# A change to a kernel

A Trainium2 kernel in raw Bass. Each change is traced through the code before it is run; then its result is given, and at the end why.

## The inputs

From the reference program:

~~~python
D_MODEL = 1024
BATCH = 1
SEQ = 128
DEPTH = 2
DEC_BATCH = 1
DEC_SEQ = 512
PAST_LEN = 128
GRID_W = 64
HEAD_DIM = 64
N_Q_HEADS = 8
N_KV_HEADS = 2
Q_PER_KV = N_Q_HEADS // N_KV_HEADS
ATTN_W = N_Q_HEADS * HEAD_DIM
KV_W = N_KV_HEADS * HEAD_DIM
WINDOW = 128
BLOCK = 128
ATTN_SCALE = 0.125
ROPE_THETA = 10000.0
NEG = -1e30
RWKV_HEADS = 4
RWKV_W = RWKV_HEADS * HEAD_DIM
DECAY_RANK = 64
ICLR_RANK = 64
GATE_RANK = 128
SHIFT_WIDTH = 3
DECAY_SCALE = 0.6065306597126334
GN_EPS = 64e-5
RWKV_IN_W = 3 * RWKV_W + GATE_RANK + 2 * DECAY_RANK + 2 * ICLR_RANK
RWKV_SPLITS = (RWKV_W, 2 * RWKV_W, 3 * RWKV_W, 3 * RWKV_W + GATE_RANK,
               3 * RWKV_W + GATE_RANK + 2 * DECAY_RANK)
FNET_GROUPS = 4
FNET_W = FNET_GROUPS * HEAD_DIM
MIX_W = ATTN_W + RWKV_W + FNET_W
IN_W = ATTN_W + 2 * KV_W + RWKV_IN_W + FNET_W
IN_SPLITS = (ATTN_W, ATTN_W + KV_W, ATTN_W + 2 * KV_W, ATTN_W + 2 * KV_W + RWKV_IN_W)
D_FF = -(-8 * D_MODEL // (3 * 256)) * 256
RMS_EPS = 1e-6
~~~

The reference program's inputs, by name, type and shape:

~~~text
x_prompt: float32 [1, 128, 1024]
x_sample: float32 [1, 512, 1024]
cache_k: float32 [1, 2, 128, 2, 64]
cache_v: float32 [1, 2, 128, 2, 64]
state_rwkv: float32 [1, 2, 2, 4, 64, 64]
c: float32 [1, 1024]
c_ctx: float32 [1024]
w_ada: float32 [2, 1024, 6144]
b_ada: float32 [2, 6144]
norm_mix_g: float32 [2, 1024]
norm_ffn_g: float32 [2, 1024]
w_in: float32 [2, 1024, 2176]
w_out: float32 [2, 1024, 1024]
attn_sink: float32 [2, 8]
rwkv_shift_w: float32 [2, 3, 1152]
rwkv_w0: float32 [2, 2, 256]
rwkv_w_up: float32 [2, 2, 64, 256]
rwkv_a0: float32 [2, 2, 256]
rwkv_a_up: float32 [2, 2, 64, 256]
rwkv_g_up: float32 [2, 128, 256]
rwkv_k_k: float32 [2, 256]
rwkv_k_a: float32 [2, 256]
rwkv_r_k: float32 [2, 4, 64]
rwkv_ln_g: float32 [2, 256]
rwkv_ln_b: float32 [2, 256]
ffn_w_in: float32 [2, 1024, 5632]
ffn_w_out: float32 [2, 2816, 1024]
norm_final_g: float32 [1024]
~~~

## The kernel

This version passes the check below. Parts that the changes do not touch are left out, as marked.

~~~python
import math
import numpy as np
import concourse.bass as bass
from concourse import mybir
from contextlib import ExitStack
D = 1024
NC_ = 128
NL = 512
T = NL + NC_
DEPTH = 2
KT = D // 128
DFF = 2816
# ... lines 13 to 63 left out
def ready_counts():
    tot, out = [0] * SLOTS, []
    for i, (_, kind, _) in enumerate(CHUNKS):
# ... lines 67 to 82 left out
UNITS = split_units()
NUNIT = len(UNITS)
UNIT_OF = {x[0]: n for n, x in enumerate(UNITS)}
NPROJ = UNIT_OF[("out", 0)]
FFN0 = UNIT_OF[("gate", 0)]
# ... lines 88 to 179 left out
    def __init__(self, sem, per_layer, primed=0):
        self.sem, self.per, self.made, self.primed = sem, per_layer, 0, primed
# ... lines 182 to 184 left out
    def upto(self, l, n):
        assert l * self.per + n + self.primed > 0
        return l * self.per + n + self.primed
# ... lines 188 to 193 left out
        self.eng, self.sem, self.n = eng, sem, 0
# ... lines 195 to 198 left out
def build(nc, I, O):
# ... lines 200 to 204 left out
    MUL, ADD, SUB, MAX = ALU.mult, ALU.add, ALU.subtract, ALU.max
    ctx = ExitStack()
    with ctx:
# ... lines 208 to 210 left out
        def sig(name, per, primed=0):
            s = Signal(ctx.enter_context(nc.semaphore(name)), per, primed)
            signals[name] = s
            return s
# ... lines 215 to 269 left out
        with ExitStack() as part:
            def sbp(name, shape):
                return part.enter_context(nc.sbuf_tensor(name, shape, f32r))
# ... lines 273 to 342 left out
        Z = mix[:, PB:PB + 1536].rearrange("p (a t) -> p a t", a=3)
        cx_table = mixv(24714, 256)
        chan_table, cos_table = mixv(22664, 512), mixv(23176, 2 * (NH + 1))
        sin_table = mixv(23690, 2 * (NH - 1))
        sums_at = (dft_rows[:, 0:2 * T].rearrange("p (a t) -> p a t", a=2), CC)
        rate_at = (uf, S2)
        mid_at = (mixv(24970, 2 * NCH).rearrange("p (d c) -> p d c", d=2), mid[:, :, :])
        end_at = (mixv(24970 + 2 * NCH, 2 * NCH).rearrange("p (d c) -> p d c", d=2), end[:, :, :])
        turned_in = mix[:, 24200:24200 + 2 * NH].rearrange("p (a t) -> p a t", a=2)
        RAW_W = 516
        Pm = mix[:, PB:PB + 6 * RAW_W].rearrange("p (m g t) -> p m g t", m=3, g=2)
        PT = mix[:, PB + 6 * RAW_W:PB + 6 * RAW_W + 4096].rearrange("p (m c g t) -> p m c g t", m=4, c=4, g=2)
        dg = mix[:, PB + 6 * RAW_W + 4096:PB + 6 * RAW_W + 4608].rearrange("p (m g t) -> p m g t", m=2, g=2)
        inv_row = mixv(PB + 6 * RAW_W + 4608, 256).rearrange("p (m t) -> p m t", m=2)
        stout = ush[0:64, 7, 0:512].rearrange("p (h a t) -> p h a t", h=2, a=2)
        h1 = rows(S2_AT, 8)
        sq = ush[:, 4:6, :]
        a1 = ush[:, 7:9, :]
        row_of_out = (qt[:, 0, :], qt[:, 1, :], qt[:, 2, :], qt[:, 3, :],
                      ush[:, 2, :], ush[:, 3, :], uf[:, 0, :], uf[:, 1, :])
        rate = (KK, KK1)
        rate_sq = (e01[:, 0, :], rot)
        bon = (late[:, 2696:2696 + T], BN1[:, :])
        vraw = raw[:, 1, 0:T]
        bonus_row = (ush[:, 0, :], BN1[:, :])
        row_of = ((h, 0, 2, 4, 6), (h1, 0, 2, 6, 4))
        xin = mix[:, 0:5 * D].rearrange("p (a t) -> p a t", a=5)
        crow = mix[0:16, 5 * D:5 * D + 128]
        xo = mix[:, 3840:3840 + 5 * D].rearrange("p (a t) -> p a t", a=5)
        grow = mix[:, 3840 + 5 * D:3840 + 6 * D]
        PS = ctx.enter_context(nc.psum_tensor("PS", [128, 8, 512], f32))
        ps = [PS[:, i, :] for i in range(8)]
        ld_const = sem("ld_const")
        ld_x = [sem(f"ld_x{t}") for t in range(5)]
        ld_tab = sem("ld_tab")
        ld_prow = [sem(f"ld_prow{l}") for l in range(DEPTH)]
        ld_par = sig("ld_par", 16 * 6)
        ld_rope = sig("ld_rope", 16)
        ld_dft = sig("ld_dft", 16 * 5)
        ld_state = [sig(f"ld_state{t}", 64) for t in range(2)]
        w_ready = [sem(f"w_ready{s}") for s in range(SLOTS)]
        side_ready = [sem(f"side_ready{s}") for s in range(len(SIDE))]
        side_at = [mixv(S2_AT, SLOT_W), mixv(22150, SLOT_W)]
        def chunk_at(key):
            return side_at[SIDE.index(key)] if key in SIDE else ring[:, CHUNK_AT[key] % SLOTS, :]
        def landed(e, key):
            if key in SIDE:
                e.wait_ge(side_ready[SIDE.index(key)], 16)
            else:
                e.wait_ge(w_ready[CHUNK_AT[key] % SLOTS], READY[CHUNK_AT[key]])
        wh_ready = sig("wh_ready", NUNIT)
        wl_ready = sig("wl_ready", NUNIT, primed=4)
        hl_ready = sig("hl_ready", 2 * KT)
        hid_split = sig("hid_split", FT)
        row_high, row_low = sig("row_high", KT), sig("row_low", KT)
        acc_ready = sig("acc_ready", NITEM)
        swap_ps, swap_read = sig("swap_ps", 5), sig("swap_read", 5)
        acc_free = [sig(f"acc_free{i}", NITEM // 2, primed=1) for i in range(2)]
        post_ready = sig("post_ready", len(POST))
        post_free = [sig(f"post_free{i}", len(POST) // 2) for i in range(2)]
        sq_ready = sig("sq_ready", 2 * KT)
        sq_used = sig("sq_used", 2 * (KT - 1))
        sq_pair = sig("sq_pair", 6)
        h_scaled = sig("h_scaled", 2 * KT)
        h_ready = sig("h_ready", 2 * KT)
        gain_ready = sig("gain_ready", 3)
        ada_done = sig("ada_done", 24)
        mrow_sb = sig("mrow_sb", 12)
        mcol_ps = sig("mcol_ps", 12)
        par_ready = sig("par_ready", 1, primed=1)
        conv_out = sig("conv_out", 9)
        pads_zero = sig("pads_zero", 1)
        rot_raw = sig("rot_raw", 5)
        rot_cos = sig("rot_cos", 5)
        rot_done = sig("rot_done", 5, primed=1)
        kv_stored = sig("kv_stored", 32)
        lora_in = sig("lora_in", 1)
        kk_raw = sig("kk_raw", 2)
        kk_sq = sig("kk_sq", 2)
        rk_raw, rk_prod = sig("rk_raw", 2), sig("rk_prod", 2)
        cum_ready = sig("cum_ready", 2)
        exps_ready = sig("exps_ready", 2)
        kk_inv = sig("kk_inv", 2)
        lo_read = sig("lo_read", 1)
        a0_ps, a0_taken = sig("a0_ps", 2), sig("a0_taken", 2)
        kk_ps, kk_root, kinv_ps, kinv_taken = (sig("kk_ps", 1), sig("kk_root", 2), sig("kinv_ps", 2),
                                               sig("kinv_taken", 2))
        ar_done = sig("ar_done", 2)
        scaled_ready = sig("scaled_ready", 2)
        s_ps, s_sb = sig("s_ps", NATT), sig("s_sb", 2 * NATT)
        nsink_ready = sig("nsink_ready", 1)
        p_exp = sig("p_exp", 2 * NATT)
        den_diag = sig("den_diag", NATT)
        pt_ps, pt_sb = sig("pt_ps", 2 * NATT), sig("pt_sb", 2 * NATT)
        pv_done = sig("pv_done", NATT)
        o_sb = sig("o_sb", NATT)
        mn_zero = sem("mn_zero")
        ctx_zero = sig("ctx_zero", 1)
        n2 = NPAIR
        s0_ps = sig("s0_ps", 4, primed=1)
        s0_sb = sig("s0_sb", 4)
        tok_ps, tok_sb = sig("tok_ps", n2), sig("tok_sb", n2)
        prod_ps, lp_sb, diag_sb, near_sb = (sig(x_, n2) for x_ in ("prod_ps", "lp_sb", "diag_sb", "near_sb"))
        left_ps, left_sb = sig("left_ps", 6 * n2), sig("left_sb", 6 * n2)
        right_ps, right_sb = sig("right_ps", 5 * n2), sig("right_sb", 5 * n2)
        unit_sb = sig("unit_sb", n2)
        ug_ps, ug_sb = sig("ug_ps", n2), sig("ug_sb", n2)
        qmn_ps, qmn_sb = sig("qmn_ps", n2), sig("qmn_sb", n2)
        nstep = sum(1 for g in GROUPS for s in chain_steps(g) if needs_state(s[5], s[2]))
        st_ps, st_sb = sig("st_ps", nstep), sig("st_sb", nstep)
        y_ps, y_sb = sig("y_ps", n2), sig("y_sb", n2)
        fin_ps, fin_sb, fin_st = sig("fin_ps", 1), sig("fin_sb", 1), sig("fin_st", 128)
        ysq_ready = sig("ysq_ready", 2)
        nsum_ready = sig("nsum_ready", 2)
        root_done = sig("root_done", 2)
        rms_inv = sig("rms_inv", 2)
        var_inv = sig("var_inv", 2)
        ft_done = sig("ft_done", 2)
        hid_sig = sig("hid_sig", NPLAIN)
        h_full = sig("h_full", KT)
        t_sum, t_high, t_split = sig("t_sum", 4), sig("t_high", 4), sig("t_split", 4)
        s_sum = sig("s_sum", 4 * NFAST)
        bh_ready, bl_ready = sig("bh_ready", 7 * NFAST), sig("bl_ready", 7 * NFAST)
        sp_done = sig("sp_done", 7 * NFAST)
        ps_copied = sig("ps_copied", 3 * NFAST)
        ps_taken = sig("ps_taken", 4 * NFAST)
        g_sig = sig("g_sig", 2 * NFAST)
        right_ready = sig("right_ready", NFAST)
        hid_high = sig("hid_high", NFAST)
        xT_ps, c_ready = sem("xT_ps"), sem("c_ready")
        xT_sb, sq_first = [[sem(f"{n_}{q_}") for q_ in range(2)] for n_ in ("xT_sb", "sq_first")]
        ld_grow, xo_ps, xo_sb, rcol_ps, rcol_sb = (sem(x_) for x_ in ("ld_grow", "xo_ps", "xo_sb", "rcol_ps", "rcol_sb"))
        y_dve, y_act, y_stored = sem("y_dve"), sem("y_act"), sem("y_stored")
        dve_own, pool_own = sem("dve_own"), sem("pool_own")
        def acc_item(name):
            i = ITEM_AT[name]
            return i, ps[i % 2], ps[2 + i % 2]
        def post_item(name):
            i = POST_AT[name]
            return i, ps[4 + 2 * (i % 2)], ps[5 + 2 * (i % 2)]
        def post_taken(e, l, name):
            i = POST_AT[name]
            e.wait_ge(post_free[i % 2].sem, post_free[i % 2].upto(l, i // 2 + 1))
        def taken(e, l, name):
            i = ITEM_AT[name]
            e.wait_ge(acc_free[i % 2].sem, acc_free[i % 2].upto(l, i // 2 + 1))
        def layer_before(e, l):
            for f in acc_free:
                e.wait_ge(f.sem, f.upto(l, 0))
        def unit_weights(l, u):
            _, ck, g, nk = UNITS[u]
            raw_w = chunk_at((l,) + ck)[:, 0:2 * nk * 128].rearrange("p (k c) -> p k c", k=nk)
            if u < 2:
                flat = h_lo[:, 4 * u:4 * u + 4, :].rearrange("p k t -> p (k t)")
                parts = [flat[:, nk * 128 * i:nk * 128 * (i + 1)].rearrange("p (k c) -> p k c", k=nk) for i in range(2)]
            elif u == NPROJ:
                parts = [rows_[:, 0:2, :].rearrange("p a t -> p (a t)")[:, 0:nk * 128].rearrange("p (k c) -> p k c", k=nk)
                         for rows_ in (row_lo[:, 13:15, :], in_lo[:, 4:6, :])]
            else:
                if u < NPROJ:
                    flat = (win0, win1)[u % 2].rearrange("p i c -> p (i c)")
                elif u == FFN0 + 2:
                    flat = wsplit
                elif u < FFN0 + 2 * NPLAIN:
                    flat = UNIT_AT[u % 2]
                else:
                    flat = F2_AT[(u - FFN0 - 2 * NPLAIN) % KT % 3]
                parts = [flat[:, nk * 128 * i:nk * 128 * (i + 1)].rearrange("p (k c) -> p k c", k=nk) for i in range(2)]
            return (l,) + ck, raw_w[:, :, 128 * g:128 * g + 128], parts[0], parts[1]
# ... lines 512 to 560 left out
        def _(e):
# ... lines 562 to 589 left out
            for n, (l, kind, i) in enumerate(CHUNKS):
# ... lines 591 to 599 left out
                if n >= SLOTS:
# ... lines 601 to 605 left out
                    else:
                        e.wait_ge(wl_ready.sem, wl_ready.upto(lo, LAST_UNIT[old] + 1))
# ... lines 608 to 653 left out
        def _(e):
# ... lines 655 to 663 left out
            for l in range(DEPTH):
                def weight_low(u):
                    _, raw_w, hi, lo = unit_weights(l, u)
                    e.wait_ge(wh_ready.sem, wh_ready.upto(l, u + 1))
                    nc.gpsimd.tensor_tensor(lo, raw_w, hi, SUB).then_inc(wl_ready(), 1)
                weight_low(0)
                weight_low(1)
                if l == 0:
                    e.dma_start(masks[:, :, :], I["t_masks"]).then_inc(ld_tab, 16)
                    e.dma_start(near[:, :, :, :], I["t_near"]).then_inc(ld_tab, 16)
                    e.dma_start(attmask[:, :], I["t_attmask"]).then_inc(ld_tab, 16)
                    e.dma_start(reset[:, :], I["t_reset"]).then_inc(ld_tab, 16)
                layer_before(e, l)
                nc.gpsimd.memset(raw[:, :, 0:1], 0.0)
                nc.gpsimd.memset(raw[:, :, 513:514], 0.0)
                nc.gpsimd.memset(raw[:, :, 642:643], 0.0).then_inc(pads_zero(), 1)
                def rate_raw(t):
                    e.wait_ge(conv_out.sem, conv_out.upto(l, 4))
                    nc.gpsimd.tensor_scalar(rate[t], ush[:, 2 + t, :], par[:, PR_KK + t:PR_KK + t + 1], None,
                                            MUL).then_inc(kk_raw(), 1)
                def bonus_raw(t):
                    nc.gpsimd.tensor_tensor(bon[t], ush[:, t, :], ush[:, 2 + t, :], MUL).then_inc(rk_raw(), 1)
                def bonus_weighted(t):
                    e.wait_ge(rk_raw.sem, rk_raw.upto(l, t + 1))
                    nc.gpsimd.tensor_scalar(bon[t], bon[t], par[:, PR_RK + t:PR_RK + t + 1], None,
                                            MUL).then_inc(rk_prod(), 1)
                between = {UNIT_OF[("rw", 7)]: (rate_raw, 0), UNIT_OF[("rw", 8)]: (rate_raw, 1),
                           UNIT_OF[("q", 0)]: (bonus_raw, 0), UNIT_OF[("q", 1)]: (bonus_raw, 1)}
                for u in range(2, UNIT_OF[("q", 2)]):
                    weight_low(u)
                    if u in between:
                        kind, t = between[u]
                        kind(t)
                e.wait_ge(ld_rope.sem, ld_rope.upto(l, 16))
                for r in range(5):
                    weight_low(UNIT_OF[("q", 2)] + r)
                    dst = qt[:, r, 0:NL] if r < 4 else kt[:, 0:NL]
                    e.wait_ge(rot_raw.sem, rot_raw.upto(l, r + 1))
                    nc.gpsimd.tensor_tensor(dst, raw[:, r % 2, 0:NL], rope[:, 0, :], MUL).then_inc(rot_cos(), 1)
                weight_low(NPROJ - 1)
                for t in range(2):
                    bonus_weighted(t)
                taken(e, l, ("kvT", 0))
                e.dma_start(O["new_k"][0, l].rearrange("s h d -> s (h d)"), kvout[:, :]).then_inc(kv_stored(16), 16)
                e.dma_start(O["new_v"][0, l].rearrange("s h d -> s (h d)"), vtok[:, 512:640]).then_inc(kv_stored(16), 16)
                def state_in(t):
                    e.wait_ge(s0_ps.sem, s0_ps.upto(l, 2 * t))
                    for d in range(2):
                        for g in range(2):
                            e.dma_start(s0in[0:64, d, 64 * g:64 * g + 64],
                                        I["state_rwkv"][0, l, d, 2 * t + g]).then_inc(ld_state[t](16), 16)
                def unit_diagonals(g):
                    for n, (p, ht, d, t) in enumerate(GROUPS[g]):
                        e.wait_ge(lp_sb.sem, lp_sb.upto(l, 4 * g + n + 1))
                        nc.gpsimd.tensor_tensor(E1D[p], LP[p][:, :, BA, :],
                                                eye64[:, :].unsqueeze(1).to_broadcast([128, 2, 64]), ADD).then_inc(
                                                    diag_sb(), 1)
                    for n, (p, ht, d, t) in enumerate(GROUPS[g]):
                        e.wait_ge(left_sb.sem, left_sb.upto(l, 24 * g + n + 1))
                        nc.gpsimd.tensor_tensor(D2[p][:, 1, :, :], D2[p][:, 0, :, :],
                                                eye64[:, :].unsqueeze(1).to_broadcast([128, 2, 64]), ADD).then_inc(
                                                    unit_sb(), 1)
                state_in(0)
                unit_diagonals(0)
                state_in(1)
                for g in range(1, 4):
                    unit_diagonals(g)
                e.wait_ge(fin_sb.sem, fin_sb.upto(l, 1))
                for t in range(2):
                    for d in range(2):
                        for g in range(2):
                            e.dma_start(O["new_s"][0, l, d, 2 * t + g],
                                        stout[:, t, d, 64 * g:64 * g + 64]).then_inc(fin_st(16), 16)
                unit_diagonals(4)
                def add_squares(la, which, k):
                    e.wait_ge(sq_ready.sem, sq_ready.upto(la, which * KT + k + 1))
                    nc.gpsimd.tensor_tensor(sq[:, 1, :], sq[:, 1, :], sq[:, 0, :], ADD).then_inc(sq_pair(), 1)
                for u in range(NPROJ, FFN0):
                    weight_low(u)
                    k = u - NPROJ - 2
                    if k in PAIR_ENDS:
                        add_squares(l, 1, k)
# ... lines 746 to 752 stand in the diff
        @block.tensor
        def _(e):
            mm = nc.tensor.matmul
            tr = nc.tensor.transpose
            e.wait_ge(ld_const, 16 * 3)
            tr(ps[6][:, 0:16], crow, ident[0:16, 0:16]).then_inc(xT_ps, 1)
            for t in range(5):
                e.wait_ge(ld_x[t], 16)
                for g in range(2):
                    n = 2 * t + g
                    if n >= 2:
                        e.wait_ge(xT_sb[g], t)
                    for k in range(4):
                        last = tr(ps[4 + n % 2][:, 128 * k:128 * k + 128],
                                  xin[:, t, 512 * g + 128 * k:512 * g + 128 * k + 128], ident)
                    last.then_inc(xT_ps, 1)
            e.wait_ge(c_ready, 3)
            def quarters(out, w, k, n, v):
                for c in range(4):
                    last = mm(out[32 * c:32 * c + 32, 0:QW], w, v[:, QW * c:QW * c + QW], start=(k == 0), stop=(k == n - 1))
                return last
            def spread(lat, cx, v):
                for at, n, c in ((0, QW, 0), (QW, QW, 1), (2 * QW, QW, 2), (3 * QW, NL - 3 * QW, 3), (NL, NC_, 3)):
                    w = mats[:, 5 + c, :]
                    out = cx[:, at - NL:at - NL + n] if at >= NL else lat[:, at:at + n]
                    last = mm(out, w, v[:, at - QW * c:at - QW * c + n], start=True, stop=True)
                return last
            for l in range(DEPTH):
                def begin(name):
                    i, lat, cx = acc_item(name)
                    e.wait_ge(acc_free[i % 2].sem, acc_free[i % 2].upto(l, i // 2))
                    return lat, cx
                def chunk(name, of=None):
                    key = (l if of is None else of,) + name
                    landed(e, key)
                    return chunk_at(key)
                def both(lat, cx, w, k, n, v):
                    mm(lat[:, :], w, v[:, 0:NL], start=(k == 0), stop=(k == n - 1))
                    return mm(cx[:, 0:NC_], w, v[:, NL:T], start=(k == 0), stop=(k == n - 1))
                def norm_part(la, which, k):
                    if la == 0 and which == 0:
                        e.wait_ge(sq_first[k % 2], k // 2 + 1)
                    else:
                        e.wait_ge(sq_ready.sem, sq_ready.upto(la, which * KT + k + 1))
                    done = sq_used if k < KT - 1 else nsum_ready
                    quarters(ps[5], onesD[:, 0:32], k, KT, sq[:, k % 2, :]).then_inc(
                        done(), 1)
                def pair_part(which, k):
                    if k < KT - 2 and k not in PAIR_ENDS:
                        return
                    la = l if which else l + 1
                    if k in PAIR_ENDS:
                        e.wait_ge(sq_pair.sem, sq_pair.upto(l, (0 if which else 3) + k // 2 + 1))
                        quarters(ps[5], onesD[:, 0:32], k - 1, KT, sq[:, 1, :]).then_inc(sq_used(2), 2)
                    else:
                        norm_part(la, which, k)
                def last_part(k):
                    if k in PAIR_ENDS:
                        e.wait_ge(sq_pair.sem, sq_pair.upto(l, 3 + k // 2 + 1))
                    else:
                        e.wait_ge(sq_ready.sem, sq_ready.upto(DEPTH, k + 1))
                    if k in PAIR_ENDS or k >= KT - 2:
                        for at, c0, step in ((0, 0, 128), (128, NL, 0)):
                            for c in range(4):
                                last = mm(ps[5][32 * c:32 * c + 32, at:at + 128], onesD[:, 0:32],
                                          sq[:, k % 2, c0 + step * c:c0 + step * c + 128],
                                          start=(k == 1 and at == 0), stop=(k == KT - 1), skip_group_check=True)
                        last.then_inc((sq_used if k < KT - 1 else nsum_ready).sem, 2 if k in PAIR_ENDS else 1)
                    if k >= 1:
                        e.wait_ge(xo_sb, k)
                    for t in range(5):
                        out = ps[4 + 2 * (k % 2)][:, 128 * t:128 * t + 128] if t < 4 else ps[7][:, 0:128]
                        last = tr(out, x[:, k, 128 * t:128 * t + 128], ident)
                    last.then_inc(xo_ps, 1)
                def warm(n):
                    for _ in range(n):
                        mm(ps[6][:, 0:256], ident, mats[:, 0:2, :], start=True, stop=True)
                def inverse(which):
                    lat, cx = begin(("inv", which))
                    if l == 0 and which == 0:
# ... lines 833 to 853 left out
                def unit(u, order, total, first=0):
                    name, ck, g, nk = UNITS[u]
                    if first == 0:
                        begin(name)
                        e.wait_ge(wl_ready.sem, wl_ready.upto(l, u + 1))
# ... lines 859 to 863 left out
                    w_hi, w_lo = unit_weights(l, u)[2:]
                    for n, (k, p) in enumerate(order, first):
                        if u in (0, FFN0) and p == 0:
                            e.wait_ge(h_ready.sem, h_ready.upto(l, which * KT + k + 1))
                        if u in (0, FFN0) and p == 2:
# ... lines 869 to 875 left out
                        w = (w_lo if p == 1 else w_hi)[:, k, :]
# ... lines 877 to 893 left out
                def product(si, q):
                    n, w_hi, w_lo = fast_slot(si, q)
                    v_hi, v_lo, _ = fast_in(q)
# ... lines 897 to 908 left out
                    for k in range(4):
                        for p in range(3):
                            last = mm(bank[:, 0:TH], (w_lo if p == 1 else w_hi)[:, k, :],
# ... lines 912 to 996 left out
                unit(UNIT_OF[("fn", 1)], fn1[:KT], 3 * KT).then_inc(lo_read(), 1)
# ... lines 998 to 1436 left out
                first_two(FFN0)
                if ahead:
                    ada_cols(3, ahead)
                for u in range(FFN0 + 2, FFN0 + 2 * NPLAIN):
# ... lines 1441 to 1461 left out
        def _(e):
# ... lines 1463 to 1490 left out
            for l in range(DEPTH):
# ... lines 1492 to 1507 left out
                def weight_high(u, of=None):
                    name = UNITS[u][0]
                    if name[0] == "f2":
                        _, m, part = name
# ... lines 1512 to 1517 left out
                    elif u >= 2 and u not in (NPROJ + 2, FFN0 + 2):
                        e.wait_ge(acc_ready.sem, acc_ready.upto(l, ITEM_AT[UNITS[u - 2][0]] + 1))
                    key, raw_w, hi, lo = unit_weights(l if of is None else of, u)
                    landed(e, key)
                    act(hi, raw_w, ACT.Copy).then_inc(wh_ready(), 1)
# ... lines 1523 to 1624 left out
                e.wait_ge(lo_read.sem, lo_read.upto(l, 1))
# ... lines 1626 to 1762 left out
                for k in range(KT):
                    if 0 < k and k + 2 < KT:
                        weight_high(NPROJ + k + 2)
                    elif k == KT - 1:
                        weight_high(FFN0)
# ... lines 1768 to 1774 left out
                weight_high(FFN0 + 1)
# ... lines 1776 to 1778 left out
                weight_high(FFN0 + 2)
# ... lines 1780 to 1831 left out
                weight_high(FFN0 + 3)
# ... lines 1833 to 1890 left out
        def _(e):
            own = Own(e, dve_own)
            V = nc.vector
            for s in signals.values():
                if s.primed:
                    e.sem_inc(s.sem, s.primed)
# ... lines 1897 to 1926 left out
            def norm_scale(l, which, tiles, low=True):
# ... lines 1928 to 1937 left out
                if tiles[-1] == KT - 1:
                    e.wait_ge(h_scaled.sem, h_scaled.upto(l, which * KT + KT))
                    if not first:
                        e.sem_inc(acc_free[i % 2](), 1)
# ... lines 1942 to 1944 left out
            def low_part(l, which, k):
                hi, lo = (h_hi, h_lo) if which else (in_hi, in_lo)
                e.wait_ge(h_ready.sem, h_ready.upto(l, which * KT + k + 1))
                for s, (a, b) in enumerate(STREAMS):
                    last = V.scalar_tensor_tensor(lo[:, k, a:b], h[:, k, a:b], mod[:, 24 * which + k, s:s + 1],
                                                  hi[:, k, a:b], ADD, SUB)
# ... lines 1951 to 1957 left out
            e.sem_inc(sq_ready(KT), KT)
            for l in range(DEPTH):
# ... lines 1960 to 1969 left out
                if l == 0:
# ... lines 1971 to 1980 left out
                    e.sem_inc(acc_free[ITEM_AT[("inv", 0)] % 2](), 1)
# ... lines 1982 to 2012 left out
                def prep(t, step):
# ... lines 2014 to 2026 left out
                    elif step == 1:
# ... lines 2028 to 2030 left out
                        own.after(V.tensor_tensor(sums[:, 1, :], rates[:, 1, :], sums[:, 1, :], SUB))
                    elif step == 2:
                        own.after(V.tensor_copy(mid_[:, 1, :].unsqueeze(2), c1[:, :, 32:33]))
                    elif step == 3:
                        own.after(V.tensor_tensor(chunks(sums), chunks(sums),
                                                  mid_.rearrange("p a c -> p (a c)").unsqueeze(2).to_broadcast(
                                                      [128, 2 * NCH, CH]), SUB))
                    elif step == 4:
                        own.after(V.tensor_tensor(mid_[:, 1, :], mid_[:, 1, :], end_[:, 1, :], ADD))
                        V.tensor_tensor(end_, end_, mid_, SUB).then_inc(cum_ready(), 1)
# ... lines 2041 to 2161 left out
                def row_lower(k):
                    e.wait_ge(row_high.sem, row_high.upto(l, ROW_AT[k] + 1))
                    V.tensor_tensor(row_lo[:, ROW_LO[k], :], row_of_out[k], row_hi[k],
                                    SUB).then_inc(row_low(), 1)
                def mirror(f):
                    taken(e, l, ("ft2", f))
                    even, odd = uf[:, f, 1:NH], uf[:, f, NH + 1:NL]
                    own.after(V.tensor_tensor(G5[:, 0:NH - 1], even, odd, SUB))
# ... lines 2170 to 2284 left out
                for t in range(2):
                    free, lat, cx = post(("mean", t))
                    y = ush[:, 2 + t, :]
                    V.tensor_tensor(y[:, 0:NL], y[:, 0:NL], lat[:, :], SUB)
                    V.tensor_tensor(y[:, NL:T], y[:, NL:T], cx[:, 0:NC_], SUB).then_inc(free(), 1)
# ... lines 2290 to 2309 left out
                def turned(k):
                    e.wait_ge(ld_grow, 16)
                    e.wait_ge(xo_ps, k + 1)
                    c = slice(128 * k, 128 * k + 128)
                    V.tensor_tensor(xo[:, 0:4, c], ps[4 + 2 * (k % 2)][:, :].rearrange("p (a t) -> p a t", a=4),
                                    grow[:, c].unsqueeze(1).to_broadcast([128, 4, 128]), MUL)
                    V.tensor_tensor(xo[:, 4, c], ps[7][:, 0:128], grow[:, c], MUL).then_inc(xo_sb, 1)
                def residual(name, m, gate_at, split):
                    free, lat, cx = ready(name)
                    for a, b, bank, at in ((0, split, lat, 0), (split, NL, cx, 0), (NL, T, cx, NL - split)):
                        if a < b:
                            s = 1 if a == NL else 0
                            last = V.scalar_tensor_tensor(x[:, m, a:b], bank[:, at:at + b - a],
                                                          mod[:, gate_at + m, s:s + 1], x[:, m, a:b], MUL, ADD)
                    last.then_inc(free(), 1)
                for m in range(KT):
                    residual(("out", m), m, 16, TH)
                norm_inverse(l, 1)
                norm_scale(l, 1, range(KT))
                def plain_gate(i):
                    free, lat, cx = ready(("gate", i))
                    e.wait_ge(hid_sig.sem, hid_sig.upto(l, i + 1))
                    e.sem_inc(free(), 1)
                def plain_up(i):
                    taken(e, l, ("gate", i))
                    free, lat, cx = ready(("up", i))
                    V.tensor_tensor(tmp[:, 0:TH], tmp[:, 0:TH], lat[:, 0:TH], MUL)
                    V.tensor_tensor(tmp[:, TH:T], tmp[:, TH:T], cx[:, 0:TH], MUL).then_inc(free(), 1)
                    taken(e, l, ("up", i))
                    own.after(V.tensor_copy(hid_hi[:, i, :], tmp))
                    V.tensor_tensor(hid_lo[:, i, :], tmp, hid_hi[:, i, :], SUB).then_inc(hid_split(), 1)
                def quarter(k, c):
                    return h[:, 4 * k:4 * k + 4, TH * c:TH * c + TH]
                def input_sum(out, a, b):
                    n = t_sum.made + 1
                    V.tensor_tensor(out, a, b, SUB).then_inc(t_sum(), 1)
                    e.wait_ge(t_sum.sem, n)
                def sum_low(q):
                    hi, lo, full = fast_in(q)
                    e.wait_ge(t_high.sem, t_high.upto(l, T_AT[q] + 1))
                    V.tensor_tensor(lo, full, hi, SUB).then_inc(t_split(), 1)
                def weight_sum(si, q):
                    n_ring, w = fast_ring(l, si)
                    s1, s2, s3 = (Sf[:, i, :].rearrange("p (k c) -> p k c", k=4) for i in range(3))
                    a11, a12, a21, a22 = (w[:, 4 * k:4 * k + 4, 128 * r:128 * r + 128] for r in range(2) for k in range(2))
                    if q == S1_:
                        e.wait_ge(w_ready[n_ring % SLOTS], READY[n_ring])
                        if si > 0:
                            e.wait_ge(bl_ready.sem, bl_ready.upto(l, 7 * (si - 1) + S4_ + 1))
                    if q == S2_:
                        e.wait_ge(s_sum.sem, s_sum.upto(l, 4 * si + 1))
                    if q == S4_:
                        e.wait_ge(bl_ready.sem, bl_ready.upto(l, 7 * si + S1_ + 1))
                    out, a, b, op = {S1_: (s1, a21, a22, ADD), S2_: (s2, s1, a11, SUB), S3_: (s3, a11, a21, SUB),
                                     S4_: (s1, a12, s2, SUB)}[q]
                    V.tensor_tensor(out, a, b, op).then_inc(s_sum(), 1)
                def block_low(si, q):
                    if q == A11:
                        weight_sum(si, S1_)
                        weight_sum(si, S2_)
                        weight_sum(si, S3_)
                    if q == S3_:
                        weight_sum(si, S4_)
                    n, hi, lo = fast_slot(si, q)
                    e.wait_ge(bh_ready.sem, bh_ready.upto(l, 7 * si + q + 1))
                    V.tensor_tensor(lo, fast_raw(l, si, q)[1], hi, SUB).then_inc(bl_ready(), 1)
                def low_ahead(si, q, step=4):
                    n = 7 * si + q + step
                    if n // 7 in fast_pairs(part_of(si)):
                        block_low(n // 7, n % 7)
                def product_sum(si, q, v, bank, op):
                    e.wait_ge(sp_done.sem, sp_done.upto(l, 7 * si + q + 1))
                    V.tensor_tensor(v, v, bank[:, 0:TH], op).then_inc(ps_taken(), 1)
                def pair_low(si, tile):
                    e.wait_ge(hid_high.sem, hid_high.upto(l, si + 1))
                    V.tensor_tensor(hid_lo[:, tile, 0:TH], E1[si % 2], hid_hi[:, tile, 0:TH], SUB)
                    V.tensor_tensor(hid_lo[:, tile, TH:T], E2, hid_hi[:, tile, TH:T], SUB).then_inc(hid_split(), 1)
                for k in range(KT):
                    e.wait_ge(h_full.sem, h_full.upto(l, k + 1))
                    if k == 3:
# ... lines 2390 to 2395 stand in the diff
                block_low(0, 0)
                sum_low(S2_)
                sum_low(S1_)
                block_low(0, 1)
                block_low(0, 2)
                plain_gate(1)
                sum_low(S3_)
                sum_low(A22)
                plain_up(1)
                block_low(0, 3)
                for part in range(len(PARTS)):
                    for si in fast_pairs(part):
                        own_x, tile = ps[6 + si % 2], si + NPLAIN - PARTS[part][0]
                        left = E1[si % 2]
                        if si > 0:
                            low_ahead(si, A11)
                        e.wait_ge(ps_copied.sem, ps_copied.upto(l, 3 * si + 1))
                        product_sum(si, A12, left, ps[5], ADD)
                        if si == 0:
                            low_ahead(si, A11)
                        if si > fast_pairs(part)[0]:
                            pair_low(si - 1, tile - 1)
                        low_ahead(si, A12)
                        low_ahead(si, S2_)
                        low_ahead(si, S1_)
                        e.wait_ge(ps_copied.sem, ps_copied.upto(l, 3 * si + 3))
                        product_sum(si, S3_, G5[:, :], own_x, ADD)
                        low_ahead(si, S3_)
                        product_sum(si, S4_, E2, ps[5], ADD)
                        low_ahead(si, S4_)
                        e.wait_ge(g_sig.sem, g_sig.upto(l, 2 * si + 1))
                        product_sum(si, A22, left, own_x, MUL)
                        e.wait_ge(g_sig.sem, g_sig.upto(l, 2 * si + 2))
                        V.tensor_tensor(E2, E2, G5[:, :], MUL).then_inc(right_ready(), 1)
                        low_ahead(si, A22)
                    pair_low(si, tile)
                    for m in range(KT):
                        residual(("f2", m, part), m, 40, TH)
                        if part < len(PARTS) - 1 and m >= 6:
                            for n in range(3) if m == 6 else (3,):
                                block_low(FAST[part + 1], n)
                        if l == DEPTH - 1 and part == len(PARTS) - 1 and m > 0:
                            turned(m - 1)
                if l == DEPTH - 1:
                    turned(KT - 1)
            e.wait_ge(rcol_ps, 1)
            V.reciprocal(rcol[:, :], ps[5][:, 256:261]).then_inc(rcol_sb, 1)
            e.wait_ge(rcol_sb, 1)
            e.wait_ge(xo_sb, KT)
            for t in (0, 2, 4):
                V.tensor_scalar(xo[:, t, :], xo[:, t, :], rcol[:, t:t + 1], None, MUL).then_inc(y_dve, 1)
        bad = [n for n, s in signals.items() if not s.check(n)]
        assert not bad, bad
INS = ["x_prompt", "x_sample", "cache_k", "cache_v", "state_rwkv", "c", "c_ctx", "w_ada", "b_ada", "norm_mix_g",
       "norm_ffn_g", "w_in", "w_out", "attn_sink", "rwkv_shift_w", "rwkv_w0", "rwkv_w_up", "rwkv_a0", "rwkv_a_up",
       "rwkv_g_up", "rwkv_k_k", "rwkv_k_a", "rwkv_r_k", "rwkv_ln_g", "rwkv_ln_b", "ffn_w_in", "ffn_w_out",
       "norm_final_g"]
OUTS = [("y_p", (1, NC_, D)), ("y_s", (1, NL, D)), ("new_k", (1, DEPTH, NC_, 2, HD)),
        ("new_v", (1, DEPTH, NC_, 2, HD)), ("new_s", (1, DEPTH, 2, 4, HD, HD))]
def tables():
    out = {}
    p = np.arange(128)
    mats = np.zeros((128, 9, 128), np.float32)
    mats[p, 0, p] = 1.0
    mats[p, 1, p ^ 16] = 1.0
    mats[:, 2, :] = 1.0 / D
    same_head = (p[:, None] // HD) == (p[None, :] // HD)
    mats[:, 3, :] = same_head
    mats[:, 4, :] = same_head / float(HD)
    for c in range(4):
        mats[32 * c, 5 + c, 0:HD] = 1.0
        mats[32 * c + 16, 5 + c, HD:128] = 1.0
    out["t_mats"] = mats
    i, t = p[:, None] % CH, np.arange(CH)[None, :]
    same = (i // SUB_CH) == (t // SUB_CH)
    m = np.zeros((128, 2, 4, CH), np.float32)
    m[:, 0, 0], m[:, 0, 1], m[:, 0, 2], m[:, 0, 3] = i < t, i <= t, same & (i < t), i <= t
    m[:, 1, 0], m[:, 1, 1], m[:, 1, 2], m[:, 1, 3] = i > t, i >= t, same & (i > t), i >= t
    out["t_masks"] = m.reshape(128, 2, 4 * CH)
    nf = np.zeros((128, 2, 4, CH), np.float32)
# ... lines 2476 to 2512 left out
def kernel(**inputs):
# ... lines 2514 to 2517 left out
    arrays, I, O = {}, {}, {}
# ... lines 2519 to 2521 left out
        I[name] = nc.dram_tensor("in_" + name, a.shape, f32, kind="ExternalInput").ap()
# ... lines 2523 to 2526 left out
    return tuple(r.results[0]["out_" + name] for name, _ in OUTS)
~~~

## The check

Each version is built for the chip and then run in the instruction-level simulator with its race detector on. The run must end, and the outputs must be finite and agree with the reference within bounds. A version can fail by a data race, a semaphore race, a deadlock, NaN or inf, wrong values, a read of memory that it has not written, or a refusal by the build. The simulator fills memory that was never written with NaN and refuses most reads of bytes that still belong to an earlier tile. The race detector takes semaphore waits and drains, with what follows from them, as order. Queue order serves between TensorE's matmuls and transposes, except in the row-tile case below; on another engine it does not order a compute instruction's write after an earlier compute instruction's read, whatever the distance. It also counts as data races, when nothing orders them, two engines on one PSUM bank and 32-partition quadrant, reads included; two matmuls from different row tiles of one tiling mode into one bank and quadrant; and two Pool instructions in which different Q7 cores both read or both write the same 16 partitions, the cores being counted from each operand's start partition. A wait on an engine's compute instruction covers its earlier compute instructions. Most reads of SBUF or PSUM bytes last written under another tensor's name are refused, padding included.

## Change 1, to the kernel above

~~~diff
--- before.py
+++ after.py
@@ -746,7 +746,8 @@
                 e.wait_ge(fin_st.sem, fin_st.upto(l, 128))
                 e.wait_ge(kv_stored.sem, kv_stored.upto(l, 32))
                 for u in range(FFN0, NUNIT):
-                    weight_low(u)
+                    if u != FFN0 + 3:
+                        weight_low(u)
                     k = u - (NUNIT - KT) - 2
                     if k in PAIR_ENDS:
                         add_squares(l + 1, 0, k)
@@ -2390,6 +2391,9 @@
                         input_sum(quarter(0, 0), quarter(0, 1), quarter(0, 0))
                         plain_gate(0)
                 input_sum(quarter(0, 1), quarter(1, 1), quarter(0, 1))
+                _, raw_w, w_hi, w_lo = unit_weights(l, FFN0 + 3)
+                e.wait_ge(wh_ready.sem, wh_ready.upto(l, FFN0 + 4))
+                V.tensor_tensor(w_lo, raw_w, w_hi, SUB).then_inc(wl_ready(), 1)
                 plain_up(0)
                 input_sum(quarter(1, 1), quarter(1, 1), quarter(0, 0))
                 input_sum(quarter(1, 0), quarter(1, 0), quarter(1, 1))
~~~

### Trace

1. Hunk 1 (Pool, FFN loop): `weight_low(u)` is skipped for u = FFN0+3. Pool loses one `wh_ready` wait, one subtract and one `wl_ready` increment per layer. Hunk 2 (Vector, after `input_sum(quarter(0, 1), ...)`): the same subtract, with the same wait `wh_ready.upto(l, FFN0 + 4)`, now increments `wl_ready` from Vector. Buffers are the raw chunk and the two halves of the unit's split area.

2. Which unit is FFN0+3? The Vector stream runs `plain_gate(0)`, `plain_up(0)`, `plain_gate(1)`, `plain_up(1)`, and the tensor engine loops over `range(FFN0 + 2, FFN0 + 2 * NPLAIN)`. With two plain pairs, the order gate 0, up 0, gate 1, up 1 makes FFN0+3 up 1. Its area is `UNIT_AT[u % 2]`, while FFN0+2 has `wsplit`.

3. Are the operands safe? ACT writes `hi` in `weight_high` after `landed(e, key)`, then increments `wh_ready`; Vector waits for that count, so raw and high bytes are both present. All three operands are SBUF, with two tensor inputs, legal for a Vector `tensor_tensor`.

4. Could `w_lo` still be read by an earlier unit? ACT waits `acc_ready.upto(l, ITEM_AT[UNITS[u - 2][0]] + 1)`, for u = FFN0+3 the product of FFN0+1, before it raises `wh_ready`. Vector follows that, so the earlier plain unit's reads are complete.

5. Do the totals still fit? Pool formerly gave NUNIT increments per layer; now Pool gives NUNIT-1 and Vector 1. `sig("wl_ready", NUNIT, primed=4)` stays balanced. Each consumer waits for a count, `l*NUNIT + u + 1 + 4`, and that count formerly named one Pool increment because Pool issued them in unit order.

6. Does count FFN0+3 (layer 0: FFN0+7 with the priming) still mean that Pool finished FFN0+2? The tensor engine's `unit` does `e.wait_ge(wl_ready.sem, wl_ready.upto(l, u + 1))` for u = FFN0+2. Pool's increments through FFN0+1 bring the semaphore to FFN0+6. The next one can be Pool's FFN0+2 or Vector's FFN0+3, unless something places Pool's first.

7. Follow Vector's dependencies. It waits for ACT's high part of FFN0+3. ACT waits for the product of FFN0+1, run by `first_two(FFN0)`; that needs low parts through FFN0+1, count FFN0+2, not Pool's FFN0+2. `plain_gate(0)` waits on `acc_ready` for gate 0 and on `hid_sig`. `input_sum` waits on Vector's own `t_sum`, and `h_full` precedes it. None of these printed waits reads a later `wl_ready` count.

8. Follow Pool's side. FFN0+2 low waits for `wh_ready` count FFN0+3 and then subtracts. ACT raises that count, and later raises FFN0+4 without waiting for Pool's subtraction. A delayed Pool instruction therefore leaves Vector free to increment first, and the tensor engine could then read FFN0+2's low half before it is written. ACT lines 1780 to 1831 are left out; a wait there could add order, but the only printed waiters on `wl_ready` are the tensor engine and the DMA stream, and neither printed chain leads back to ACT before FFN0+3.

9. Other direction: can Pool's FFN0+4 increment satisfy the wait for FFN0+3? Pool no longer waits for that low part itself. The f2 high's conditions lie in lines 1512 to 1517, left out, so that overtaking is undecided. The finding does not need it.

10. The DMA stream also waits `wl_ready.upto(lo, LAST_UNIT[old] + 1)` before refilling a slot. Where the last unit is FFN0+2, the same ambiguity applies to reuse of the raw bytes; whether one is so is in left-out tables.

11. Could the new Vector wait close a cycle? It needs ACT's FFN0+3 high, which needs up 0's product. Vector's `plain_up(0)` comes later, but `acc_ready` for up 0 is raised by the tensor engine before that evacuation. The printed chain has no cycle; ACT's left-out lines cannot be decided.

12. Weighing: bytes and operands hold, and the counts balance. The defect is two engines incrementing one counting semaphore with no order between FFN0+2 on Pool and FFN0+3 on Vector, while the tensor engine waits on the count between them. In ordinary timing Pool probably arrives first, so the values may be right, but the detector judges order. The forecast is a semaphore race, with a resulting data race on the `wsplit` low half as the second form.

Verdict before the run: it fails with a semaphore race (chance of passing: 14 in 100).

### Result

The version failed with a semaphore race.

~~~text
SemaphoreRace: DVE (I-22603) increments semaphore 121:wl_ready from 32 to 33 and is not ordered after PE (I-6206)'s wait for it >= 32, which can be met by Pool (I-713) (incremented it to 32) and also by this update: on hardware the wait may pass after either.
~~~

## Trying a fix

Steps 6 and 8 found it: 32 is the tensor engine's FFN0+7 count, met by Pool's FFN0+2; DVE's 32-to-33 is FFN0+3, unordered after either. Vector must follow Pool's increment, and, against step 9's reverse overtaking, Pool's FFN0+4 must follow Vector's.

~~~diff
--- before.py
+++ after.py
@@ -749,4 +749,6 @@
                     if u != FFN0 + 3:
                         weight_low(u)
+                    else:
+                        e.wait_ge(wl_ready.sem, wl_ready.upto(l, u + 1))
                     k = u - (NUNIT - KT) - 2
                     if k in PAIR_ENDS:
@@ -2394,4 +2396,5 @@
                 _, raw_w, w_hi, w_lo = unit_weights(l, FFN0 + 3)
                 e.wait_ge(wh_ready.sem, wh_ready.upto(l, FFN0 + 4))
+                e.wait_ge(wl_ready.sem, wl_ready.upto(l, FFN0 + 3))
                 V.tensor_tensor(w_lo, raw_w, w_hi, SUB).then_inc(wl_ready(), 1)
                 plain_up(0)
~~~

Vector now increments after Pool's FFN0+2, and Pool resumes at FFN0+4 after Vector, so each count names one completed low part in unit order. No increment is added. The new risk is a cycle: Pool's FFN0+2 needs only an ACT high part issued before the one Vector already awaits, and Vector needs nothing later from Pool on printed lines. Left-out ACT waits or a hidden data race remain possible, but look unlikely. Chance of passing: 86 in 100.

The patched version passed the check.

The run confirms that the two waits close the reported race without a deadlock; the patched version was not run on a chip. The patch cures the fault and keeps the subtraction on Vector. Whether Pool's FFN0+4 "must" be held rests on left-out lines 1512 to 1517, so that hunk, tested only with the other, may add more order than needed. The other "must", that Vector follow Pool's increment, is stricter than the rule: an order of Vector's increment after the tensor engine's wait would also have served.

## Why change 1 failed

A wait for a count shows that a unit's low part is done only if no increment outside that count can stand in for one of those counted. By the race check's rule, an increment that a wait did not count is safe when it is ordered after that wait, or after the increments that the wait counted. Before the change Pool made them all in unit order, apart from the priming.

A run on the chip could go wrong: the engines are unsynchronized, and the tensor engine could read FFN0+2's low half before Pool writes it (not run).

The trace in hindsight. The forecast was right about the semaphore race; the message names no data race. Steps 6 to 8 decided it and hold. Step 8 left open whether hidden ACT lines add order; the message settles that none orders Vector's increment behind the tensor engine's wait or behind Pool's increment. Step 7's reading of `plain_gate(0)` leans on the left-out helper `ready`. Step 9, on overtaking by FFN0+4, stays undecided for the failing version, and the patched version closes that way with Pool's wait. Step 10, on ring reuse, stays undecided too, but each count there now names its unit again. Step 11's doubt about a cycle is answered by the patched version, which keeps Vector's wait for the high part, adds two more and ends.

To carry over. When one of a series of increments moves to another engine, check that each count that something waits for can still be reached only by the work it names. Balanced totals do not show this; each increment that a wait does not count must be ordered after that wait or after the increments that the wait counts, unless it cannot stand in for one of those counted anyway.
